# A change to a kernel

A Trainium2 kernel in Tile for eight cores. Each change is traced through the code before it is run; then its result is given, and at the end why.

## The inputs

From the reference program:

~~~python
D_MODEL = 1024
BATCH = 1
SEQ = 1024
DEPTH = 1
HEAD_DIM = 64
A_Q_HEADS = 8
A_KV_HEADS = 2
B_HEADS = 8
D_MIX = (A_Q_HEADS + B_HEADS) * HEAD_DIM
A_Q_W = A_Q_HEADS * HEAD_DIM
A_KV_W = A_KV_HEADS * HEAD_DIM
B_W = B_HEADS * HEAD_DIM
D_IN = A_Q_W + 2 * A_KV_W + 3 * B_W
WINDOW = 128
BLOCK = 128
ROT_DIMS = HEAD_DIM // 4
ROPE_THETA = 500000.0
GRID_W = 64
NA_ROWS_MAX = 8
NA_COLS = 16
N_EXPERTS = 32
TOP_K = 4
D_FF = 1024
SWIGLU_LIMIT = 7.0
SWIGLU_ALPHA = 1.702
MOE_BLOCK = 128
EPS = 1e-5
NEG = -1e30
kernel_name = "hybrid_swa_natten_moe_adaln"
_first_inputs = setup_float32
_narrow_inputs = setup_float32
_drawn_inputs = setup_float32
def setup_float32(seed: int = 0) -> dict:
    key = jax.random.key(0)
    ks = jax.random.split(key, 20)
    f32 = jnp.float32
    nrm = lambda k, shape, sc: jax.random.normal(k, shape, f32) * sc
    return {
        "x": nrm(ks[0], (BATCH, SEQ, D_MODEL), 1.0),
        "c": nrm(ks[1], (BATCH, D_MODEL), 1.0),
        "w_ada": nrm(ks[2], (DEPTH, D_MODEL, 6 * D_MODEL), D_MODEL ** -0.5),
        "b_ada": nrm(ks[3], (DEPTH, 6 * D_MODEL), 0.02),
        "w_in": nrm(ks[4], (DEPTH, D_MODEL, D_IN), D_MODEL ** -0.5),
        "sink": nrm(ks[5], (DEPTH, A_Q_HEADS), 1.0),
        "rpb": nrm(ks[6], (DEPTH, B_HEADS, 2 * NA_ROWS_MAX - 1, 2 * NA_COLS - 1), 0.5),
        "g_out_a": 1.0 + nrm(ks[7], (DEPTH, A_Q_W), 0.02),
        "g_out_b": 1.0 + nrm(ks[8], (DEPTH, B_W), 0.02),
        "w_out": nrm(ks[9], (DEPTH, D_MIX, D_MODEL), D_MIX ** -0.5),
        "w_router": nrm(ks[10], (DEPTH, D_MODEL, N_EXPERTS), D_MODEL ** -0.5),
        "b_router": nrm(ks[11], (DEPTH, N_EXPERTS), 0.01),
        "w_gate_up": nrm(ks[12], (DEPTH, N_EXPERTS, D_MODEL, 2 * D_FF), D_MODEL ** -0.5),
        "b_gate_up": nrm(ks[13], (DEPTH, N_EXPERTS, 2 * D_FF), 0.01),
        "w_down": nrm(ks[14], (DEPTH, N_EXPERTS, D_FF, D_MODEL), D_FF ** -0.5),
        "b_down": nrm(ks[15], (DEPTH, N_EXPERTS, D_MODEL), 0.01),
        "g_final": 1.0 + nrm(ks[16], (D_MODEL,), 0.02),
    }
def setup_float32(seed=0):
    import zlib
    import numpy as np
    out = dict(_first_inputs(seed))
    spreads = {}
    factors = {}
    for name, (base, spread) in spreads.items():
        noise = np.random.default_rng([zlib.crc32(name.encode()), seed]).standard_normal(out[name].shape)
        drawn = base * np.exp(spread * noise) if base else spread * noise
        out[name] = __import__('jax').numpy.asarray(drawn.astype(out[name].dtype))
    for name, factor in factors.items():
        out[name] = (out[name] * factor).astype(out[name].dtype)
    return out
def setup_float32(seed=0):
    out = dict(_narrow_inputs(seed))
    wider = {'sink': 6.69,
     'g_out_a': 3.14,
     'g_out_b': 3.15,
     'b_gate_up': 12.0,
     'b_down': 12.0,
     'g_final': 3.26}
    for name, times in wider.items():
        mean = out[name].mean()
        out[name] = (mean + times * (out[name] - mean)).astype(out[name].dtype)
    return out
def setup_float32(seed=0):
    import zlib
    import numpy as np
    out = dict(_drawn_inputs(seed))
    spreads = {}
    factors = {}
    for name, (base, spread) in spreads.items():
        noise = np.random.default_rng([zlib.crc32(name.encode()), seed]).standard_normal(out[name].shape)
        drawn = base * np.exp(spread * noise) if base else spread * noise
        out[name] = __import__('jax').numpy.asarray(drawn.astype(out[name].dtype))
    for name, factor in factors.items():
        out[name] = (out[name] * factor).astype(out[name].dtype)
    return out
def setup_inputs():
    return {k: jnp.asarray(v).astype(jnp.bfloat16) for k, v in setup_float32(0).items()}
~~~

## The kernel

This version passes the check below. Parts that the changes do not touch are left out, as marked.

~~~python
import numpy as np
import ml_dtypes
import concourse.bass as bass
import concourse.tile as tile
from concourse import mybir
from concourse.kernels.custom_comms.mesh import tile_mesh_allgather_device, tile_mesh_alltoall_device
BF = mybir.dt.bfloat16
F32 = mybir.dt.float32
ALU = mybir.AluOpType
ACTF = mybir.ActivationFunctionType
AX = mybir.AxisListType
RG = [list(range(8))]
NEG = -1e30
P = 128
# ... lines 15 to 20 left out
FP16 = mybir.dt.float16
I32 = mybir.dt.int32
U32 = mybir.dt.uint32
ET = mybir.EngineType
def consts_np():
# ... lines 26 to 28 left out
    cs, sn = np.cos(ang).astype(np.float32), np.sin(ang).astype(np.float32)
# ... lines 30 to 32 left out
    maskA = np.zeros((128, 384), np.float32)
    maskA[:, 0:128] = np.where(k >= q, 0, NEG)
    maskA[:, 256:384] = np.where(k <= q, 0, NEG)
    qq = np.arange(64)
    cst = np.clip(qq - 8, 0, 48)
    D = np.zeros((32, 64, 64), np.float32)
    for kk in range(64):
        for qv in range(64):
            if cst[qv] <= kk < cst[qv] + 16:
                D[kk - qv + 15, kk, qv] = 1.0
# ... lines 43 to 54 stand in the diff
    iota64 = np.tile(np.arange(64, dtype=np.float32), (128, 1))
    rpack = np.concatenate([tokid, trash, iota16, iota64], axis=1)
    R = np.zeros((32, 2, 8, 128), np.float32)
# ... lines 58 to 60 left out
    return (np.ascontiguousarray(f32pack), np.ascontiguousarray(bfpack),
            np.ascontiguousarray(D.reshape(32, 4096).astype(ml_dtypes.bfloat16)),
            np.ascontiguousarray(rpack), np.ascontiguousarray(rpack.astype(np.float16)), np.ascontiguousarray(R.reshape(32, 2048).astype(np.float16)))
# ... lines 64 to 69 left out
def colrow(nc, s, out, col, n):
    for h in range(0, n, 4):
# ... lines 72 to 74 left out
        nc.scalar.copy(out=out[:, h * P:(h + 4) * P], in_=gp[:].rearrange("p a b -> p (a b)"))
def phase_attention(tc, ins, s):
    nc = tc.nc
    cp, wp, ps, big = s.cp, s.wa, s.ps, s.big
    pid = s.pid
    ld, ld2 = nc.sync, nc.scalar
    f32p, bfp, Dt, rpk, rpk16, Rk = consts_np()
    wada = big.tile([P, 8, 6, P], BF, name="wada")
    hT = big.tile([P, 8, 1024], BF, name="hT")
    wqkv = big.tile([P, 8, 384], BF, name="wqkv")
# ... lines 85 to 93 stand in the diff
    Dm = big.tile([P, 4096], BF, name="Dm")
    c8 = cp.tile([8, P], BF, name="c8")
    ld2.dma_start(out=c8[:], in_=ins["c"][0, :].rearrange("(a p) -> a p", p=P))
    cf_t = nc.inline_tensor(f32p, name="cf_tab")
# ... lines 98 to 105 stand in the diff
    nc.scalar.activation(out=ct[:], in_=c8[:], func=ACTF.Exp, scale=-1.0)
    chain = []
    def paced(d, lag):
        if len(chain) >= lag:
            tc.add_manual_dep(d.ins, chain[-lag].ins.name, mybir.DependencyInfo(mybir.DependencyClass.Sync, mybir.DependencyReason.DATA), reason="pace")
        chain.append(d)
    wa_v = ins["w_ada"][0].rearrange("(k p) (s c) -> p k s c", p=P, s=6)
    def load_ada(sec):
        paced(ld.dma_start(out=wada[:, :, sec, :], in_=wa_v[:, :, sec, bass.ds(pid * P, P)]), 3)
# ... lines 115 to 118 left out
    for j in range(8):
        if j % 2 == 0:
            xt = big.tile([P, 2, 1024], BF, name=f"xt{j // 2}", tag=f"xt{j // 2}")
        paced(ld.dma_start(out=xt[:, j % 2, :], in_=ins["x"][0, j * P:(j + 1) * P, :]), 3)
        xts.append(xt[:, j % 2, :])
    win = ins["w_in"]
    kvh = pid // 4
    offs = [pid * 64, pid * 64 + 768, kvh * 64 + 512, pid * 64 + 1280, kvh * 64 + 640, pid * 64 + 1792]
    for g, o_ in enumerate(offs):
# ... lines 128 to 139 stand in the diff
    ld.dma_start(out=gouts[0:4, :], in_=ins["g_out_a"][0, :].rearrange("(a p) -> a p", p=P))
    ld.dma_start(out=gouts[4:8, :], in_=ins["g_out_b"][0, :].rearrange("(a p) -> a p", p=P))
    for sec in range(2, 6):
# ... lines 143 to 164 stand in the diff
    nc.vector.reciprocal(ct2[:], ct1[:])
    ca = wp.tile([8, P], F32, name="ca")
    nc.vector.tensor_mul(ca[:], ct2[:], c8[:])
    cps = ps.tile([P, 8], F32, name="cps", tag="mm")
    nc.tensor.transpose(cps[:], ca[:], identf[0:8, 0:8])
# ... lines 170 to 172 left out
    mod = cp.tile([P, 48], F32, name="mod")
# ... lines 174 to 187 left out
    def mod_use(h):
        s0, s1 = secs[h]
        sl = slice(8 * s0, 8 * s1)
# ... lines 191 to 197 left out
    for j in range(8):
        xt = xts[j]
        tp = ps.tile([P, 8, P], BF, name="tp", tag="tp")
# ... lines 201 to 212 left out
    s.mod, s.sc1 = mod, sc1
# ... lines 214 to 228 left out
    nc.scalar.copy(out=rowb[:], in_=rbp[:])
    gmb = big.tile([P, 1024], F32, name="gmb", tag="xt0")
    scb = big.tile([P, 1024], F32, name="scb", tag="xt1")
    shb = big.tile([P, 1024], F32, name="shb", tag="xt2")
    gT = cp.tile([P, 8], F32, name="gT")
    wr = Dm[:, 3072:3584].bitcast(F32).rearrange("p (k c) -> p k c", k=8)
    wrf = Dm[:, 3584:4096].bitcast(F32).rearrange("p (k c) -> p k c", k=8)
    br = cp.tile([P, 32], F32, name="br")
    def mod_rows():
        mod_use(1)
        nc.vector.tensor_scalar(out=mod[:, 32:40], in0=mod[:, 32:40], scalar1=1.0, scalar2=None, op0=ALU.add)
        mtp = ps.tile([32, P], F32, name="mtp", tag="tp")
        nc.tensor.transpose(mtp[:], mod[:, 16:48], identf)
        mts = big.tile([32, P], F32, name="mts")
# ... lines 243 to 256 stand in the diff
        for half in range(2):
            tb = ps.tile([P, 32, 16], F32, name="tb", tag="mm")
            for kk in range(32):
                for h in range(2):
                    nc.tensor.matmul(tb[64 * h:64 * h + 64, kk, 0:15], lhsT=Dv[:, half * 32 + kk, :], rhs=rpbT[:, :], start=True, stop=True)
            dst0 = T2b[0:64, :].rearrange("p (o k) -> p k o", k=64)
            nc.vector.tensor_scalar(out=dst0[:, half * 32:half * 32 + 32, :], in0=tb[0:64, :, 0:15], scalar1=8.0, scalar2=None, op0=ALU.mult)
# ... lines 264 to 271 stand in the diff
            nc.tensor.matmul(pj[:], lhsT=hT[:, k, j * P:(j + 1) * P], rhs=wq2[:, k, :], start=(k == 0), stop=(k == 7))
        nc.vector.scalar_tensor_tensor(out=qkv[:, j, :], in0=pj[:], scalar=rs[:, j:j + 1], in1=rowb[:], op0=ALU.mult, op1=ALU.add)
        xr = qkv[:, j, 0:256].rearrange("p (g c) -> p g c", g=2)
        t1 = wp.tile([P, 2, 16], F32, name="t1", tag="t1")
        t2 = wp.tile([P, 2, 16], F32, name="t2", tag="t2")
        nc.vector.tensor_mul(t1[:], xr[:, :, 0:16], rope[:, j:j + 1, 0:16].to_broadcast([P, 2, 16]))
        nc.vector.tensor_mul(t2[:, :, 0:8], xr[:, :, 8:16], rope[:, j:j + 1, 16:24].to_broadcast([P, 2, 8]))
        nc.vector.tensor_mul(t2[:, :, 8:16], xr[:, :, 0:8], rope[:, j:j + 1, 24:32].to_broadcast([P, 2, 8]))
        nc.vector.tensor_add(xr[:, :, 0:16], t1[:], t2[:])
    def qk_t(j):
        tq = ps.tile([P, 2, P], BF, name="tq", tag="tp")
# ... lines 283 to 302 stand in the diff
            Sb = SbA[actr[0] % 3]
# ... lines 304 to 357 stand in the diff
             ((A, 6), 7), ((A, 7), 7), ((B, 5), 7), ((B, 6), 7), ((B, 7), 7)]
    q_s, q_x, q_o = [u for u in units], [], []
    tail_x = [True]
    left = [8, 8]
    done_t = -1
    def unit_step():
        nonlocal q_s, q_x, q_o
        if q_s and q_s[0][1] <= done_t:
# ... lines 366 to 381 left out
    for step in range(40):
        if step < 8:
            proj(step)
            if step == 1:
                bias_tables()
            if step == 3:
                mod_part(1)
# ... lines 389 to 412 stand in the diff
    ta = big.tile([P, 1024], F32, name="ta")
    x2 = cp.tile([P, 1024], F32, name="x2")
    s2 = cp.tile([P, 2], F32, name="s2")
    xT = Dm[:, 0:2048].bitcast(F32).rearrange("p (k c) -> p k c", k=8)
    z = big.tile([P, 1024], F32, name="z", tag="xt3")
    for br_ in range(2):
        tp = ps.tile([P, 4, P], BF, name="tp", tag="tp")
        for g in range(4):
            nc.tensor.transpose(tp[:, g, :], orx[br_][:, 2 * g:2 * g + 2, :].rearrange("p r c -> p (r c)"), ident)
# ... lines 422 to 425 left out
    for br_ in range(2):
        for n in range(2):
            sl = slice(n * 512, (n + 1) * 512)
# ... lines 429 to 441 left out
    for n in range(2):
# ... lines 443 to 445 left out
        if n == 0:
            nc.scalar.copy(out=xT[:, 0:4, :], in_=xp[:])
        else:
            nc.vector.tensor_copy(out=xT[:, 4:8, :], in_=xp[:])
    s.x2 = x2
    nc.vector.tensor_mul(z[:, 512:1024], x2[:, 512:1024], scb[:, 512:1024])
    s2s = cp.tile([P, 1], F32, name="s2s")
    nc.gpsimd.tensor_add(s2s[:], s2[:, 0:1], s2[:, 1:2])
    r2 = cp.tile([P, 1], F32, name="r2")
    rsq(nc, wp, s, r2[:], s2s[:], 1.0 / 1024, 1e-5, 1)
# ... lines 456 to 462 stand in the diff
        nc.vector.scalar_tensor_tensor(out=h2[:, sl], in0=z[:, sl], scalar=r2[:], in1=shb[:, sl], op0=ALU.mult, op1=ALU.add)
    h2_half(0)
    L = cp.tile([P, 32], F32, name="L")
    nc.vector.scalar_tensor_tensor(out=L[:], in0=lg[:], scalar=r2[:], in1=br[:], op0=ALU.mult, op1=ALU.add)
# ... lines 467 to 469 left out
    nc.vector.tensor_scalar(out=nv[:], in0=v8[:, 0:1], scalar1=-1.0, scalar2=None, op0=ALU.mult)
# ... lines 471 to 475 left out
    nc.vector.scalar_tensor_tensor(out=gm[:], in0=L[:], scalar=v8[:, 3:4], in1=eL[:], op0=ALU.is_ge, op1=ALU.mult, accum_out=gs[:])
    gr = cp.tile([P, 1], F32, name="gr")
    nc.vector.reciprocal(gr[:], gs[:])
    G = cp.tile([P, 32], F32, name="G")
    nc.vector.tensor_scalar(out=G[:], in0=gm[:], scalar1=gr[:], scalar2=None, op0=ALU.mult)
    tile_mesh_allgather_device(tc, s.Ga[:], G[:], "R p e -> S p R e", replica_groups=RG)
# ... lines 482 to 500 stand in the diff
    Gl = rp.tile([P, 8, 8], F32, name="Gl")
    nc.vector.tensor_copy(out=Gl[:], in_=s.Ga[:, :, bass.ds((s.pid_dve // 2) * 8, 8)])
    Mb = rp.tile([P, 8, 8], BF, name="Mb")
    nc.vector.tensor_scalar(out=Mb[:], in0=Gl[:], scalar1=0.0, scalar2=None, op0=ALU.is_gt)
    pp = ps.tile([P, 8, 8], F32, name="posp", tag="mm")
    nc.tensor.matmul(pp[:], lhsT=s.U, rhs=Mb[:], start=True, stop=False)
    for j in range(7):
        nc.tensor.matmul(pp[:, j + 1:8, :], lhsT=s.ones[:], rhs=Mb[:, j:j + 1, :].to_broadcast([P, 7 - j, 8]), start=False, stop=(j == 6))
    cps = ps.tile([P, 8], F32, name="cntp", tag="mm")
# ... lines 510 to 529 left out
    def counts():
        cnt = rp.tile([P, 8], F32, name="cnt")
        nc.vector.tensor_copy(out=cnt[:], in_=cps[:])
        cnti = cp.tile([1, 32], I32, name="cnti")
        nc.vector.tensor_copy(out=cnti[:, 0:8], in_=cnt[0:1, :])
        nc.vector.tensor_scalar(out=cnti[:, 8:16], in0=cnt[0:1, :], scalar1=1.0, scalar2=512.0, op0=ALU.max, op1=ALU.min)
        c5 = rp.tile([1, 8], F32, name="c5")
        nc.vector.tensor_scalar(out=c5[:], in0=cnt[0:1, :], scalar1=-512.0, scalar2=1.0, op0=ALU.add, op1=ALU.max)
        nc.vector.tensor_scalar(out=cnti[:, 18:26], in0=c5[:], scalar1=512.0, scalar2=None, op0=ALU.min)
        nc.vector.tensor_reduce(out=cnti[:, 16:17], in_=cnt[0:1, 0:3], axis=AX.X, op=ALU.max)
        nc.vector.tensor_reduce(out=cnti[:, 17:18], in_=cnt[0:1, 3:8], axis=AX.X, op=ALU.max)
        ivd = rp.tile([P, 8, 8], F32, name="ivd")
        nc.vector.tensor_tensor(out=ivd[:], in0=s.rpk[:, 0:8].unsqueeze(1).to_broadcast([P, 8, 8]), in1=cnt[:].unsqueeze(2).to_broadcast([P, 8, 8]), op=ALU.is_ge)
        s.cnti, s.ivd = cnti, ivd
    s.counts = counts
def route_part(tc, s, e0, e1, hi=0, mid=None):
    nc = tc.nc
    ps, rp = s.ps, s.rp
    ne = e1 - e0
# ... lines 549 to 573 left out
def phase_moe(tc, ins, s):
    nc = tc.nc
    cp, ps, mp = s.cp, s.ps, s.mp
    bgT = s.bgT
    xgb = s.xgb
    xgT, hid = s.xgT, s.hid
# ... lines 580 to 582 left out
    cs, ns, mxs = [], [], []
    def vals():
        why = "counts of 0/1 masks over 1024 tokens, clamped where they size an access"
        for out, lo, hi, mn, mx in ((cs, 0, 8, 0, 1024), (ns, 8, 16, 1, 512), (mxs, 16, 18, 0, 1024)):
            _, v = nc.values_load_multi_w_load_instructions(s.cnti[0:1, lo:hi], engs, min_val=mn, max_val=mx, skip_runtime_bounds_check_because=why)
# ... lines 588 to 590 left out
    def nest(c, lo, hi, base, fn):
        if lo >= hi:
            return
        with tc.If(c > base + P * lo):
# ... lines 595 to 601 stand in the diff
            col = seg * 4 + ch
            nc.gpsimd.indirect_dma_start(out=b[:], out_offset=None, in_=s.h2all[:, :], in_offset=bass.IndirectOffsetOnAxis(ap=s.idx[:, e, col:col + 1], axis=0), bounds_check=1151, oob_is_err=True)
        return one
    def gather_all(e):
        if e < 8:
            g = gather(e, 0)
            g(0)
            nest(cs[e], 1, 4, 0, g)
    def transp(e, seg):
        def one(ch):
            b = buf(e, seg, ch)
            tp = ps.tile([P, 8, P], BF, name="tp", tag="tp")
            for k in range(8):
                nc.tensor.transpose(tp[:, k, :], b[:, k * P:(k + 1) * P], s.ident)
            nc.vector.tensor_copy(out=xgT[e % 2][:, :, ch * P:(ch + 1) * P], in_=tp[:])
        return one
# ... lines 618 to 624 left out
        for i, eng in enumerate((nc.tensor, nc.scalar, nc.vector)):
# ... lines 626 to 643 left out
    def down(e, seg):
        wgu, wd = s.w(e)
        def one(ch):
            H = hid[e % 2]
            col = seg * 4 + ch
            y = s.wm.tile([P, 1024], BF, name="y", tag="y")
            for n in range(2):
                py = ps.tile([P, 512], F32, name="py", tag="o")
                for m in range(4):
                    nc.tensor.matmul(py[:], lhsT=H[:, m, ch * P:(ch + 1) * P], rhs=wd[:, m, n * 512:(n + 1) * 512], start=(m == 0), stop=(m == 3))
                nc.scalar.mul(out=y[:, n * 512:(n + 1) * 512], in_=py[:], mul=s.gsl[:, e, col:col + 1])
            sc = nc.gpsimd.indirect_dma_start(out=s.part[:, :], out_offset=bass.IndirectOffsetOnAxis(ap=s.idx[:, e, col:col + 1], axis=0), in_=y[:], in_offset=None, compute_op=ALU.add)
            if seg == 0:
                for o_ in scat.setdefault(e, []):
                    tc.declare_no_dep(sc.ins, o_.ins, reason="disjoint rows")
                scat[e].append(sc)
        return one
    route_part(tc, s, 0, 2, mid=vals)
# ... lines 662 to 685 stand in the diff
        ffn(0, ns[0])
        for e in range(8):
            if e + 1 < 8:
# ... lines 689 to 694 stand in the diff
            if e == 2:
                second(0, 3, mxs[0])
        second(3, 8, mxs[1])
    return run
# ... lines 699 to 720 stand in the diff
    st = s.big.tile([P, 1], F32, name="st")
    nc.gpsimd.tensor_add(st[:], s3[:, 0:1], s3[:, 1:2])
    r32 = s.big.tile([P, 1], F32, name="r32")
    rsq(nc, s.big, s, r32[:], st[:], 1.0 / 1024, 1e-5, 1)
# ... lines 725 to 731 stand in the diff
            eng = nc.sync if h == 0 else nc.scalar
            eng.dma_start(out=outs[0][0, h * 512:(h + 1) * 512, n * 512:(n + 1) * 512].rearrange("(r p) n -> p r n", p=P), in_=fall[:, n, 4 * h:4 * h + 4, :])
def kernel(tc, ins, outs):
    nc = tc.nc
    s = K()
    s.pid = nc.sync.partition_id()
    s.pid_dve = nc.vector.partition_id()
# ... lines 739 to 751 stand in the diff
            wgu = pool.tile([P, 8, 1024], BF, name=f"wgu{e}", tag=f"wgu{slot}")
            wd = pool.tile([P, 4, 1024], BF, name=f"wd{e}", tag=f"wd{slot}")
            pieces = []
            for gm in range(2):
                for kh in range(4):
                    pieces.append((wgu[:, 2 * kh:2 * kh + 2, gm * 512:(gm + 1) * 512], ins["w_gate_up"][0, e, 256 * kh:256 * kh + 256, bass.ds(half * 512 + gm * 1024, 512)].rearrange("(k p) n -> p k n", p=P)))
            for kh in range(4):
                pieces.append((wd[:, kh:kh + 1, :], ins["w_down"][0, e, bass.ds(half * 512 + kh * 128, 128), :].rearrange("(k p) n -> p k n", p=P)))
            for o_, i_ in pieces:
                d = nc.sync.dma_start(out=o_, in_=i_)
                if len(prev) >= 3:
                    tc.add_manual_dep(d.ins, prev[-3].ins.name, mybir.DependencyInfo(mybir.DependencyClass.Sync, mybir.DependencyReason.DATA), reason="pace")
                prev.append(d)
            wt[e] = (wgu, wd)
        s.w = lambda e: wt[e]
        s.Ga = cp.tile([P, 8, 32], F32, name="Ga")
        ones = cp.tile([P, P], BF, name="ones")
        nc.gpsimd.memset(ones[:], 1.0)
        s.ones = ones
        s.mhalf = cp.tile([P, 8], F32, name="mhalf")
        nc.gpsimd.memset(s.mhalf[:], -0.5)
# ... lines 773 to 780 stand in the diff
        def late_loads():
            for gm in range(2):
                for e in range(8):
# ... lines 784 to 790 stand in the diff
                nc.sync.dma_start(out=s.part[384 * j:384 * j + 384, :].rearrange("(p a) (b n) -> p (a b) n", p=P, b=2), in_=zz[:].unsqueeze(1).to_broadcast([P, 6, 512]))
            nc.sync.dma_start(out=s.h2all[1024:1152, :].rearrange("p (b n) -> p b n", b=2), in_=zz[:].unsqueeze(1).to_broadcast([P, 2, 512]))
            load_w(0, we, 0)
            load_w(1, we, 1)
        s.late_loads = late_loads
        def bias_gu():
            for gm in range(2):
                bp = s.ps.tile([P, 32], BF, name="bp", tag="tp")
# ... lines 799 to 832 stand in the diff
~~~

## The check

Each version is built for the chip and then run in the instruction-level simulator with its race detector on. The run must end, and the outputs must be finite and agree with the reference within bounds. A version can fail by a data race, a semaphore race, a deadlock, NaN or inf, wrong values, a read of memory that it has not written, or a refusal by the build. The simulator fills memory that was never written with NaN and refuses most reads of bytes that still belong to an earlier tile. Tile gives a tile its slot at its first write; tiles of one tag take their slots in the order in which the code first writes them, while other ready work may be reordered; a deadlock over slots is found when the kernel is built.

## Change 1, to the kernel above

~~~diff
--- before.py
+++ after.py
@@ -43,12 +43,10 @@
             else:
                 D[31, kk, qv] = 1.0
     ident = np.eye(128, dtype=np.float32)
-    sh1 = (q == k + 64).astype(np.float32)
-    sh2 = (q == k - 64).astype(np.float32)
     U = (q < k).astype(np.float32)
     tokid = (np.arange(8)[None, :] * 128 + np.arange(128)[:, None]).astype(np.float32)
     f32pack = np.concatenate([ident, rope], axis=1)
-    bfpack = np.concatenate([ident, maskA, sh1, sh2, U], axis=1).astype(ml_dtypes.bfloat16)
+    bfpack = np.concatenate([ident, U, maskA], axis=1).astype(ml_dtypes.bfloat16)
     slot = tokid.copy()
     trash = 1024 + np.arange(128, dtype=np.float32)[:, None]
     iota16 = np.tile(np.arange(16, dtype=np.float32), (128, 1))
@@ -85,9 +83,8 @@
     wq2 = big.tile([P, 8, 384], BF, name="wq2")
     qkv = big.tile([P, 8, 384], BF, name="qkv")
     qkT = big.tile([P, 2, 1024], BF, name="qkT")
-    vsh = big.tile([P, 7, 64], BF, name="vsh")
     T2b = big.tile([P, 960], BF, name="T2b")
-    T2s = big.tile([P, 512], BF, name="T2s")
+    T2s = big.tile([P, 576], BF, name="T2s")
     SbA = [big.tile([P, 385], F32, name=f"SbA{i}") for i in range(3)]
     rowb = big.tile([P, 384], F32, name="rowb")
     o = [big.tile([P, 8, 64], BF, name=f"o{i}") for i in range(2)]
@@ -98,8 +95,9 @@
     cf = cp.tile([P, 128], F32, name="cf")
     ld2.dma_start(out=cf[:], in_=cf_t[:, 0:128])
     cb_t = nc.inline_tensor(bfp, name="cb_tab")
-    cb = cp.tile([P, 896], BF, name="cb")
-    ld2.dma_start(out=cb[:, 0:128], in_=cb_t[:, 0:128])
+    cb = cp.tile([P, 256], BF, name="cb")
+    maskA = big.tile([P, 384], BF, name="maskA")
+    ld2.dma_start(out=cb[:], in_=cb_t[:, 0:256])
     bada = cp.tile([48, P], BF, name="bada")
     ld2.dma_start(out=bada[:], in_=ins["b_ada"][0, :].rearrange("(a p) -> a p", p=P))
     ct = wp.tile([8, P], F32, name="ct")
@@ -128,12 +126,12 @@
         paced(ld.dma_start(out=wqkv[:, :, g * 64:(g + 1) * 64], in_=win[0, :, bass.ds(o_, 64)].rearrange("(k p) n -> p k n", p=P)), 3)
     rcf = big.tile([P, 256], F32, name="rcf")
     ld2.dma_start(out=rcf[:], in_=cf_t[:, 128:384])
-    ld2.dma_start(out=cb[:, 128:896], in_=cb_t[:, 128:896])
+    ld2.dma_start(out=maskA[:], in_=cb_t[:, 256:640])
     rpbT = cp.tile([32, 15], BF, name="rpbT")
     nc.vector.memset(rpbT[:], NEG)
     with nc.allow_non_contiguous_dma(reason="tiny"):
         ld.dma_start(out=rpbT[0:31, :], in_=ins["rpb"][0, bass.ds(pid, 1), :, :].rearrange("a o m -> m (a o)"))
-    ld.dma_start(out=Dm[0:32, :], in_=nc.inline_tensor(Dt, name="d_tab")[:])
+    paced(ld.dma_start(out=Dm[0:32, :], in_=nc.inline_tensor(Dt, name="d_tab")[:]), 3)
     sinkb = cp.tile([P, 1], BF, name="sinkb")
     ld.dma_start(out=sinkb[:], in_=ins["sink"][0:1, bass.ds(pid, 1)].to_broadcast([P, 1]))
     gouts = cp.tile([8, P], BF, name="gouts")
@@ -143,22 +141,18 @@
         load_ada(sec)
     wo = big.tile([P, 8, 1024], BF, name="wo")
     for k in range(4):
-        ld.dma_start(out=wo[:, 2 * k:2 * k + 2, :], in_=ins["w_out"][0, 256 * k:256 * k + 256, :].rearrange("(r p) n -> p r n", p=P))
-    xown = cp.tile([P, 1024], BF, name="xown")
-    ld.dma_start(out=xown[:], in_=ins["x"][0, bass.ds(pid * P, P), :])
+        paced(ld.dma_start(out=wo[:, 2 * k:2 * k + 2, :], in_=ins["w_out"][0, 256 * k:256 * k + 256, :].rearrange("(r p) n -> p r n", p=P)), 3)
+    xown = big.tile([P, 1024], BF, name="xown")
+    paced(ld.dma_start(out=xown[:], in_=ins["x"][0, bass.ds(pid * P, P), :]), 3)
     wr_bf = big.tile([P, 8, 32], BF, name="wr_bf")
-    ld.dma_start(out=wr_bf[:], in_=ins["w_router"][0].rearrange("(k p) n -> p k n", p=P))
-    br_bf = cp.tile([P, 32], BF, name="br_bf")
+    paced(ld.dma_start(out=wr_bf[:], in_=ins["w_router"][0].rearrange("(k p) n -> p k n", p=P)), 3)
+    br_bf = big.tile([P, 32], BF, name="br_bf")
     ld.dma_start(out=br_bf[:], in_=ins["b_router"][0:1, :].to_broadcast([P, 32]))
-    s.bd = cp.tile([32, 1024], BF, name="bd")
-    ld.dma_start(out=s.bd[:], in_=ins["b_down"][0])
     s.late_loads()
     identf = cf[:]
     rope = rcf[:].rearrange("p (j c) -> p j c", j=8)
     ident = cb[:, 0:128]
-    maskA = cb[:, 128:512]
-    sh1, sh2 = cb[:, 512:640], cb[:, 640:768]
-    s.ident, s.identf, s.U = ident, identf, cb[:, 768:896]
+    s.ident, s.identf, s.U = ident, identf, cb[:, 128:256]
     ct1 = wp.tile([8, P], F32, name="ct1")
     nc.vector.tensor_scalar(out=ct1[:], in0=ct[:], scalar1=1.0, scalar2=None, op0=ALU.add)
     ct2 = wp.tile([8, P], F32, name="ct2")
@@ -243,14 +237,18 @@
         nc.vector.tensor_copy(out=mts[:], in_=mtp[:])
         scr = s.scr
         ld.dma_start(out=scr[:, :], in_=mts[:])
-        for i, dst in enumerate((gmb, shb, scb, s.gfb)):
+        for i, dst in enumerate((gmb, shb, scb)):
             ld.dma_start(out=dst[:], in_=scr[8 * i:8 * i + 8, :].rearrange("(o a) p -> o (a p)", o=1).to_broadcast([P, 1024]))
     def router_prep():
         nc.vector.tensor_mul(wr, wr_bf[:], mod[:, 32:40].unsqueeze(2).to_broadcast([P, 8, 32]))
         nc.vector.tensor_copy(out=wrf, in_=wr_bf[:])
+        bcp = ps.tile([32, 1], F32, name="bcp", tag="mm")
+        for k in range(8):
+            nc.tensor.matmul(bcp[:], lhsT=wrf[:, k, :], rhs=mod[:, 24 + k:25 + k], start=(k == 0), stop=(k == 7))
+        bcs = big.tile([32, 1], F32, name="bcs")
+        nc.vector.tensor_copy(out=bcs[:], in_=bcp[:])
         brp = ps.tile([P, 32], F32, name="brp", tag="mm")
-        for k in range(8):
-            nc.tensor.matmul(brp[:], lhsT=mod[:, 24 + k:25 + k].to_broadcast([P, P]), rhs=wrf[:, k, :], start=(k == 0), stop=(k == 7))
+        nc.tensor.matmul(brp[:], lhsT=bcs[:].to_broadcast([32, P]), rhs=identf[0:32, 0:32], start=True, stop=True)
         nc.vector.tensor_add(br[:], brp[:], br_bf[:])
     def bias_tables():
         Dv = Dm[0:32, :].rearrange("m (k q) -> m k q", q=64)
@@ -264,8 +262,10 @@
             dst1 = T2b[64:128, 64:960].rearrange("p (o k) -> p k o", k=64)
             nc.scalar.mul(out=dst1[:, half * 32:half * 32 + 32, :], in_=tb[64:128, :, 0:14], mul=8.0)
         nc.gpsimd.memset(T2b[64:128, 0:64], 0.0)
-        nc.gpsimd.tensor_copy(out=T2s[0:64, :], in_=T2b[0:64, 192:704])
-        nc.gpsimd.tensor_copy(out=T2s[64:128, :], in_=T2b[64:128, 256:768])
+        nc.gpsimd.memset(T2s[0:64, 512:576], NEG)
+        nc.gpsimd.memset(T2s[64:128, 0:64], NEG)
+        nc.gpsimd.tensor_copy(out=T2s[0:64, 0:512], in_=T2b[0:64, 192:704])
+        nc.gpsimd.tensor_copy(out=T2s[64:128, 64:576], in_=T2b[64:128, 256:768])
     def proj(j):
         pj = ps.tile([P, 384], F32, name="pj", tag="mm")
         for k in range(8):
@@ -283,20 +283,25 @@
         for g in range(2):
             nc.tensor.transpose(tq[:, g, :], qkv[:, j, g * P:(g + 1) * P], ident)
         nc.scalar.copy(out=qkT[:, :, j * P:(j + 1) * P], in_=tq[:])
-    def shifted(a, b):
-        pv = ps.tile([P, 7, 64], F32, name="pv", tag="mm")
-        nc.tensor.matmul(pv[:, a:b, :], lhsT=sh1, rhs=qkv[:, a:b, 320:384], start=True, stop=False)
-        nc.tensor.matmul(pv[:, a:b, :], lhsT=sh2, rhs=qkv[:, a + 1:b + 1, 320:384], start=False, stop=True)
-        nc.vector.tensor_copy(out=vsh[:, a:b, :], in_=pv[:, a:b, :])
     st_u = {}
     actr = [0]
+    def window(u):
+        br_, j = u
+        if br_ == 0:
+            lo, hi = max(0, j - 1), min(7, j + 1)
+            return lo, (hi - lo + 1) * P
+        if 2 <= j <= 5:
+            return j - 2, 576
+        return (0 if j < 2 else 4), 512
     def scores(u):
         br_, j = u
-        S = ps.tile([P, 512], F32, name="S", tag="mm")
+        blk, nk = window(u)
+        hp = slice(64 * br_, 64 * br_ + 64)
+        S = ps.tile([P, 1024], F32, name="S", tag="S")
+        for c0 in range(0, nk, 512):
+            c1 = min(c0 + 512, nk)
+            nc.tensor.matmul(S[:, c0:c1], lhsT=qkT[hp, 0, j * P:(j + 1) * P], rhs=qkT[hp, 1, blk * P + c0:blk * P + c1], start=True, stop=True)
         if br_ == 0:
-            lo, hi = max(0, j - 1), min(7, j + 1)
-            nk = (hi - lo + 1) * P
-            nc.tensor.matmul(S[:, 0:nk], lhsT=qkT[0:64, 0, j * P:(j + 1) * P], rhs=qkT[0:64, 1, lo * P:(hi + 1) * P], start=True, stop=True)
             mo = P if j == 0 else 0
             bias = maskA[:, mo:mo + nk]
             init = nsink[:]
@@ -304,54 +309,48 @@
             actr[0] += 1
             off, ne = 384 - nk, nk + 1
         else:
-            nk = 512
-            for h in range(2):
-                r = 2 * j + h
-                st = min(max(r - 4, 0), 8)
-                nc.tensor.matmul(S[64 * h:64 * h + 64, :], lhsT=qkT[64:128, 0, r * 64:(r + 1) * 64], rhs=qkT[64:128, 1, st * 64:st * 64 + 512], start=True, stop=True)
-            if 2 <= j <= 5:
+            if nk == 576:
                 bias = T2s[:]
             else:
-                r = 2 * j
-                st = min(max(r - 4, 0), 8)
-                bo = (st - r + 7) * 64
+                bo = (2 * blk - 2 * j + 7) * 64
                 bias = T2b[:, bo:bo + 512]
             init = -NEG
-            Sb = wp.tile([P, 512], F32, name="Sb", tag="Sb", bufs=3)
-            off, ne = 0, 512
+            Sb = wp.tile([P, 576], F32, name="Sb", tag="Sb")
+            off, ne = 0, nk
         nm = wp.tile([P, 1], F32, name="nm", tag="nm", bufs=3)
         nc.vector.tensor_tensor_reduce(out=Sb[:, off:off + nk], in0=S[:, 0:nk], in1=bias, scale=-0.125, scalar=init, op0=ALU.add, op1=ALU.min, accum_out=nm[:])
-        Pb = wp.tile([P, 513], BF, name="Pb", tag="Pb", bufs=4)
+        Pb = wp.tile([P, 577], BF, name="Pb", tag="Pb", bufs=4)
         den = wp.tile([P, 1], F32, name="den", tag="den", bufs=4)
         nc.scalar.activation(out=Pb[:, 0:ne], in_=Sb[:, off:off + ne], func=ACTF.Exp, bias=nm[:], scale=-1.0, accum_out=den[:])
         st_u[u] = [nk, Pb, den, None]
+    ctr = [0]
     def ptrans(u):
-        br_, j = u
         nk, Pb, den, _ = st_u[u]
-        pt = ps.tile([P, 4, P], BF, name="pt", tag="tp")
-        for b in range(nk // P):
+        pt = ps.tile([P, 5, P], BF, name="pt", tag="tp")
+        PT = wp.tile([P, 5, P], BF, name="PT", tag="PT", bufs=3)
+        eng = nc.scalar.copy if ctr[0] % 3 == 2 else nc.vector.tensor_copy
+        ctr[0] += 1
+        nf = nk // P
+        for b in range(nf):
             nc.tensor.transpose(pt[:, b, :], Pb[:, b * P:(b + 1) * P], ident)
-        PT = wp.tile([P, 4, P], BF, name="PT", tag="PT", bufs=3)
-        nc.vector.tensor_copy(out=PT[:, 0:nk // P, :], in_=pt[:, 0:nk // P, :])
+        if nk % P:
+            nc.tensor.transpose(pt[0:64, nf, :], Pb[:, nf * P:nf * P + 64], ident)
+        eng(out=PT[:, 0:nf, :], in_=pt[:, 0:nf, :])
+        if nk % P:
+            eng(out=PT[0:64, nf, :], in_=pt[0:64, nf, :])
         st_u[u][3] = PT
     def outp(u):
         br_, j = u
+        blk, nk = window(u)
         nk, Pb, den, PT = st_u[u]
         rd = wp.tile([P, 1], F32, name="rd", tag="rd", bufs=3)
         nc.vector.reciprocal(rd[:], den[:])
         O = ps.tile([P, 64], F32, name="O", tag="o")
-        if br_ == 0:
-            nb = nk // P
-            lo = max(0, j - 1)
-            for b in range(nb):
-                nc.tensor.matmul(O[:], lhsT=PT[:, b, :], rhs=qkv[:, lo + b, 256:320], start=(b == 0), stop=(b == nb - 1))
-        else:
-            for b in range(4):
-                for h in range(2):
-                    r = 2 * j + h
-                    st = min(max(r - 4, 0), 8)
-                    rhs = qkv[:, st // 2 + b, 320:384] if st % 2 == 0 else vsh[:, (st - 1) // 2 + b, :]
-                    nc.tensor.matmul(O[64 * h:64 * h + 64, :], lhsT=PT[:, b, 64 * h:64 * h + 64], rhs=rhs, start=(b == 0), stop=(b == 3))
+        c = 256 + 64 * br_
+        nb = (nk + P - 1) // P
+        for b in range(nb):
+            kp = min(P, nk - b * P)
+            nc.tensor.matmul(O[:], lhsT=PT[0:kp, b, :], rhs=qkv[0:kp, blk + b, c:c + 64], start=(b == 0), stop=(b == nb - 1))
         nc.scalar.mul(out=o[br_][:, j, :], in_=O[:], mul=rd[:])
     A, B = 0, 1
     units = [((A, 0), 1), ((A, 1), 2), ((A, 2), 3), ((B, 0), 3), ((B, 1), 3), ((A, 3), 4), ((B, 2), 4), ((A, 4), 5), ((A, 5), 6), ((B, 3), 6), ((B, 4), 6),
@@ -389,24 +388,21 @@
                 gps = ps.tile([P, 8], BF, name="gps", tag="tp")
                 nc.tensor.transpose(gps[:], gouts[:], ident[0:8, 0:8])
                 nc.vector.tensor_copy(out=gT[:], in_=gps[:])
-            if step == 6:
-                mod_rows()
-        if 2 <= step < 10:
-            qk_t(step - 2)
-            done_t = step - 2
-            if done_t == 4:
-                shifted(0, 4)
-            if done_t == 6:
-                shifted(4, 6)
-            if done_t == 7:
-                shifted(6, 7)
         unit_step()
-        if 6 <= step < 10:
+        if 5 <= step < 10:
             unit_step()
-        if step == 10:
+        if 1 <= step < 9:
+            qk_t(step - 1)
+            done_t = step - 1
+        if step == 9:
+            mod_rows()
+        if step == 11:
             router_prep()
         if not (q_s or q_x or q_o):
             break
+    wps = ps.tile([P, 512], F32, name="wps", tag="o")
+    for r in range(8):
+        nc.tensor.matmul(wps[:], lhsT=ident, rhs=wo[:, 0, 0:512], start=(r == 0), stop=(r == 7))
     so = cp.tile([P, 2], F32, name="so")
     ro2 = cp.tile([P, 2], F32, name="ro2")
     mT = Dm[:, 2048:3072].rearrange("p (k c) -> p k c", k=8)
@@ -456,7 +452,7 @@
     lg = ps.tile([P, 32], F32, name="lg", tag="mm")
     for k in range(8):
         nc.tensor.matmul(lg[:], lhsT=xT[:, k, :], rhs=wr[:, k, :], start=(k == 0), stop=(k == 7))
-    h2 = cp.tile([P, 1024], BF, name="h2")
+    h2 = big.tile([P, 1024], BF, name="h2")
     s.h2 = h2
     def h2_half(n):
         sl = slice(n * 512, (n + 1) * 512)
@@ -482,19 +478,12 @@
     tile_mesh_allgather_device(tc, s.h2all[0:1024, :], h2[:], "R p n -> S (R p) n", replica_groups=RG)
     silu0 = cp.tile([P, 1], F32, name="silu0")
     nc.scalar.activation(out=silu0[:], in_=nv[:], func=ACTF.Silu)
+    s.bias_gu()
     GT = cp.tile([32, P], BF, name="GT")
-    def bdown():
-        Gt = ps.tile([32, P], F32, name="Gt", tag="mm")
-        nc.tensor.transpose(Gt[:], G[:], identf)
-        nc.vector.tensor_copy(out=GT[:], in_=Gt[:])
-        for n in range(2):
-            sl = slice(n * 512, (n + 1) * 512)
-            yb = ps.tile([P, 512], F32, name="yb", tag="o")
-            nc.tensor.matmul(yb[:], lhsT=GT[:], rhs=s.bd[:, sl], start=True, stop=True)
-            zb = s.hid[1][:].rearrange("p a b -> p (a b)").bitcast(F32)[:, sl]
-            nc.vector.tensor_mul(zb, yb[:], s.gfb[:, sl])
-            nc.gpsimd.tensor_add(x2[:, sl], x2[:, sl], zb)
-    s.bdown = bdown
+    Gt = ps.tile([32, P], F32, name="Gt", tag="mm")
+    nc.tensor.transpose(Gt[:], G[:], identf)
+    nc.vector.tensor_copy(out=GT[:], in_=Gt[:])
+    s.GT = GT
 def route_common(tc, s):
     nc = tc.nc
     cp, ps, rp = s.cp, s.ps, s.rp
@@ -595,7 +584,7 @@
             fn(lo)
             nest(c, lo + 1, hi, base, fn)
     def buf(e, seg, ch):
-        return xgb[8 + ch] if seg else xgb[4 * (e % 2) + ch]
+        return xgb[8 + (e % 3)] if seg else xgb[4 * (e % 2) + ch]
     def gather(e, seg):
         def one(ch):
             b = buf(e, seg, ch)
@@ -662,24 +651,28 @@
     gather_all(0)
     gather_all(1)
     route_part(tc, s, 2, 8)
-    s.bdown()
-    s.bias_gu()
-    with tc.If(mxs[0] > 512):
-        route_part(tc, s, 0, 3, hi=1)
-    with tc.If(mxs[1] > 512):
-        route_part(tc, s, 3, 8, hi=1)
+    def second_prep(e0, e1, c):
+        with tc.If(c > 512):
+            route_part(tc, s, e0, e1, hi=1)
+            for e in range(e0, min(e1, e0 + 3)):
+                with tc.If(cs[e] > 512):
+                    gather(e, 1)(0)
     def second(e0, e1, c):
         with tc.If(c > 512):
             for e in range(e0, e1):
                 with tc.If(cs[e] > 512):
                     n2 = nc.values_load(s.cnti[0:1, 18 + e:19 + e], nd, min_val=1, max_val=512)
-                    for ch in range(4):
-                        gather(e, 1)(ch)
-                    for ch in range(4):
-                        transp(e, 1)(ch)
+                    g, t, d = gather(e, 1), transp(e, 1), down(e, 1)
+                    if e >= e0 + 3:
+                        g(0)
+                    t(0)
+                    def more(ch):
+                        g(ch)
+                        t(ch)
+                    nest(cs[e], 1, 4, 512, more)
                     ffn(e, n2)
-                    for ch in range(4):
-                        down(e, 1)(ch)
+                    d(0)
+                    nest(cs[e], 1, 4, 512, d)
     def run():
         transp_all(0)
         gather_all(2)
@@ -689,6 +682,10 @@
                 transp_all(e + 1)
                 ffn(e + 1, ns[e + 1])
             gather_all(e + 3)
+            if e == 0:
+                second_prep(0, 3, mxs[0])
+            if e == 5:
+                second_prep(3, 8, mxs[1])
             d = down(e, 0)
             d(0)
             nest(cs[e], 1, 4, 0, d)
@@ -699,22 +696,28 @@
 def phase_final(tc, ins, outs, s):
     nc = tc.nc
     cp, ps = s.cp, s.ps
+    gfb = s.big.tile([P, 1024], F32, name="gfb")
+    gfin = s.big.tile([P, 1024], BF, name="gfin")
+    bd = s.big.tile([32, 1024], BF, name="bd")
+    nc.sync.dma_start(out=bd[:], in_=ins["b_down"][0])
+    nc.sync.dma_start(out=gfb[:], in_=s.scr[24:32, :].rearrange("(o a) p -> o (a p)", o=1).to_broadcast([P, 1024]))
+    nc.sync.dma_start(out=gfin[:], in_=ins["g_final"][:].unsqueeze(0).to_broadcast([P, 1024]))
     prx = s.big.tile([P, 2, 8, 512], BF, name="prx")
     fall = s.big.tile([P, 2, 8, 512], BF, name="fall")
     x3 = s.big.tile([P, 1024], F32, name="x3")
     s3 = s.big.tile([P, 2], F32, name="s3")
+    wps = ps.tile([P, 512], F32, name="wps", tag="o")
+    for r in range(24):
+        nc.tensor.matmul(wps[:], lhsT=s.ident, rhs=s.ident.unsqueeze(1).to_broadcast([P, 4, P]), start=(r == 0), stop=(r == 23))
     for n in range(2):
         tile_mesh_alltoall_device(tc, prx[:, n], s.part[0:1024, n * 512:(n + 1) * 512], "R (S p) n -> S p R n", replica_groups=RG)
     for n in range(2):
-        if n == 0:
-            wps = ps.tile([P, 512], F32, name="wps", tag="o")
-            for r in range(16):
-                nc.tensor.matmul(wps[:], lhsT=s.ident, rhs=s.gfin[:, 0:512], start=(r == 0), stop=(r == 15))
         yp = ps.tile([P, 512], F32, name="yp", tag="mm")
+        nc.tensor.matmul(yp[:], lhsT=s.GT[:], rhs=bd[:, n * 512:(n + 1) * 512], start=True, stop=False)
         for r in range(8):
-            nc.tensor.matmul(yp[:], lhsT=s.ident, rhs=prx[:, n, r, :], start=(r == 0), stop=(r == 7))
+            nc.tensor.matmul(yp[:], lhsT=s.ident, rhs=prx[:, n, r, :], start=False, stop=(r == 7))
         sl = slice(n * 512, (n + 1) * 512)
-        nc.vector.tensor_mul(x3[:, sl], yp[:], s.gfb[:, sl])
+        nc.vector.tensor_mul(x3[:, sl], yp[:], gfb[:, sl])
         nc.vector.tensor_add(x3[:, sl], x3[:, sl], s.x2[:, sl])
         junk = s.big.tile([P, 512], BF, name=f"junk3{n}")
         nc.scalar.activation(out=junk[:], in_=x3[:, sl], func=ACTF.Square, accum_out=s3[:, n:n + 1])
@@ -725,7 +728,7 @@
     fin = s.big.tile([P, 1024], BF, name="fin")
     for n in range(2):
         sl = slice(n * 512, (n + 1) * 512)
-        nc.vector.scalar_tensor_tensor(out=fin[:, sl], in0=x3[:, sl], scalar=r32[:], in1=s.gfin[:, sl], op0=ALU.mult, op1=ALU.mult)
+        nc.vector.scalar_tensor_tensor(out=fin[:, sl], in0=x3[:, sl], scalar=r32[:], in1=gfin[:, sl], op0=ALU.mult, op1=ALU.mult)
         tile_mesh_allgather_device(tc, fall[:, n], fin[:, sl], "R p n -> S p R n", replica_groups=RG)
     for n in range(2):
         for h in range(2):
@@ -739,13 +742,14 @@
     s.h2all = nc.dram_tensor("h2all", [1152, 1024], BF)
     s.part = nc.dram_tensor("part", [1152, 1024], BF)
     half = s.pid % 2
-    with tc.manual_schedule(engines={ET.PE, ET.Activation, ET.DVE, ET.Pool}), tc.sbuf_pool(name="cp", bufs=1) as cp, tc.psum_pool(name="ps", bufs=2) as ps, tc.sbuf_pool(name="we", bufs=1) as we:
+    with tc.manual_schedule(engines={ET.PE, ET.Activation, ET.DVE, ET.Pool}), tc.sbuf_pool(name="cp", bufs=1) as cp, tc.sbuf_pool(name="we", bufs=1) as we:
         s.cp = cp
         class PS:
             def tile(self, shape, dt, name=None, tag=None):
-                n = {"mm": 4, "tp": 2, "o": 2}[tag]
-                return ps.tile(shape, dt, name=name, tag=tag, bufs=n)
+                n = s.psb[tag]
+                return s.psp.tile(shape, dt, name=name, tag=tag, bufs=n)
         s.ps = PS()
+        s.psb = {"mm": 2, "tp": 2, "o": 2, "S": 1}
         wt = {}
         prev = []
         def load_w(e, pool, slot):
@@ -773,8 +777,6 @@
         s.bgT = cp.tile([P, 2, 32], F32, name="bgT")
         s.rpk = cp.tile([P, 9], F32, name="rpk")
         s.rpk16 = cp.tile([P, 89], FP16, name="rpk16")
-        s.gfb = cp.tile([P, 1024], F32, name="gfb")
-        s.gfin = cp.tile([P, 1024], BF, name="gfin")
         s.scr = nc.dram_tensor("scr", [32, P], F32)
         brs = [cp.tile([32, P], BF, name=f"bgr{gm}") for gm in range(2)]
         _, _, _, rpk, rpk16, Rk = consts_np()
@@ -784,7 +786,6 @@
                     nc.sync.dma_start(out=brs[gm][4 * e:4 * e + 4, :], in_=ins["b_gate_up"][0, e, bass.ds(half * 512 + gm * 1024, 512)].rearrange("(m p) -> m p", p=P))
             nc.sync.dma_start(out=s.rpk[:], in_=nc.inline_tensor(np.ascontiguousarray(rpk[:, 0:9]), name="rpk_tab")[:])
             nc.sync.dma_start(out=s.rpk16[:], in_=nc.inline_tensor(rpk16, name="rpk16_tab")[:])
-            nc.sync.dma_start(out=s.gfin[:], in_=ins["g_final"][:].unsqueeze(0).to_broadcast([P, 1024]))
             zz = s.big.tile([P, 512], BF, name="zz")
             nc.gpsimd.memset(zz[:], 0.0)
             for j in range(3):
@@ -799,34 +800,35 @@
                 nc.tensor.transpose(bp[:], brs[gm][:], s.ident[0:32, 0:32])
                 nc.vector.tensor_copy(out=s.bgT[:, gm, :], in_=bp[:])
         s.bias_gu = bias_gu
-        with tc.sbuf_pool(name="biga", bufs=1) as big, tc.sbuf_pool(name="wa", bufs=2) as wa:
+        with tc.psum_pool(name="psa", bufs=2) as s.psp, tc.sbuf_pool(name="biga", bufs=1) as big, tc.sbuf_pool(name="wa", bufs=2) as wa:
             s.wa = wa
             s.big = big
             phase_attention(tc, ins, s)
-        with tc.sbuf_pool(name="wl", bufs=1, reuse_waits="tile") as wl, tc.sbuf_pool(name="mp", bufs=1, reuse_waits="tile") as mp:
-            s.mp = mp
-            for e in range(2, 5):
-                load_w(e, wl, e)
-            s.xgb = [mp.tile([P, 1024], BF, name=f"xgb{i}") for i in range(8)]
-            s.tmp = [[mp.tile([P, 512], BF, name=f"{nm}{i}") for i in range(2)] for nm in ("g", "u", "t")]
-            for t in s.tmp[1] + s.tmp[2]:
-                nc.scalar.copy(out=t[:], in_=s.h2[:, 0:512])
-            xgT = [mp.tile([P, 8, 512], BF, name=f"xgT{i}") for i in range(2)]
-            hid = [mp.tile([P, 4, 512], BF, name=f"hid{i}") for i in range(2)]
-            s.xgT, s.hid = xgT, hid
-            with tc.sbuf_pool(name="rp", bufs=1, reuse_waits="tile") as rp:
-                s.rp = rp
-                s.Rk = rp.tile([32, 2048], FP16, name="Rk")
-                nc.sync.dma_start(out=s.Rk[:], in_=nc.inline_tensor(Rk, name="rk_tab")[:])
-                route_common(tc, s)
-                s.counts()
-                for e in range(5, 8):
-                    load_w(e, we if e < 7 else wl, e - 5)
-                moe = phase_moe(tc, ins, s)
-            with tc.sbuf_pool(name="wm", bufs=4, reuse_waits="tile") as wm:
-                s.wm = wm
-                s.xgb += [wm.tile([P, 1024], BF, name=f"xgx{i}", bufs=1) for i in range(4)]
-                moe()
-        with tc.sbuf_pool(name="bigc", bufs=1) as big:
-            s.big = big
-            phase_final(tc, ins, outs, s)
+        s.psb = {"mm": 4, "tp": 2, "o": 2}
+        with tc.psum_pool(name="psm", bufs=2) as s.psp:
+            with tc.sbuf_pool(name="wl", bufs=1, reuse_waits="tile") as wl, tc.sbuf_pool(name="mp", bufs=1, reuse_waits="tile") as mp:
+                s.mp = mp
+                for e in range(2, 5):
+                    load_w(e, wl, e)
+                s.xgb = [mp.tile([P, 1024], BF, name=f"xgb{i}") for i in range(8)]
+                s.tmp = [[mp.tile([P, 512], BF, name=f"{nm}{i}") for i in range(2)] for nm in ("g", "u", "t")]
+                for t in s.tmp[1] + s.tmp[2]:
+                    nc.scalar.copy(out=t[:], in_=s.ones[:, 0:1].to_broadcast([P, 512]))
+                xgT = [mp.tile([P, 8, 512], BF, name=f"xgT{i}") for i in range(2)]
+                hid = [mp.tile([P, 4, 512], BF, name=f"hid{i}") for i in range(2)]
+                s.xgT, s.hid = xgT, hid
+                with tc.sbuf_pool(name="rp", bufs=1, reuse_waits="tile") as rp:
+                    s.rp = rp
+                    s.Rk = rp.tile([32, 2048], FP16, name="Rk")
+                    nc.sync.dma_start(out=s.Rk[:], in_=nc.inline_tensor(Rk, name="rk_tab")[:])
+                    route_common(tc, s)
+                    s.counts()
+                    for e in range(5, 8):
+                        load_w(e, we if e < 7 else wl, e - 5)
+                    with tc.sbuf_pool(name="wm", bufs=3, reuse_waits="tile") as wm:
+                        s.wm = wm
+                        s.xgb += [wm.tile([P, 1024], BF, name=f"xgx{i}", bufs=1) for i in range(3)]
+                        phase_moe(tc, ins, s)()
+            with tc.sbuf_pool(name="bigc", bufs=1) as big:
+                s.big = big
+                phase_final(tc, ins, outs, s)
~~~

### Trace

1. Hunks in order.
 - Constants: `bfpack` becomes ident, U, maskA; sh1 and sh2 go.
 - Tiles: `vsh` goes, `T2s` grows to 576, `cb` shrinks to 256, `maskA` becomes a `big` tile.
 - Loads: the Dm, wo, xown and wr_bf loads become `paced`; xown, br_bf and h2 move to `big`; `s.bd` goes.
 - `mod_rows` drops gfb; `router_prep` builds br through `bcp`, `bcs`, `brp`; `bias_tables` adds two memsets.
 - Attention: one score window of up to 576 keys in a two-bank tile under tag "S"; `ptrans` with up to five blocks; `outp` without `vsh`; step order changed; `wps` matmuls.
 - `bias_gu` and the GT transpose move into attention; `bdown` goes.
 - MoE: `buf` uses three second-segment buffers; `second_prep`, `second` and `run` change.
 - Final: gfb, gfin and bd are loaded there; yp gains the GT matmul.
 - Pools: PSUM splits into `psa` and `psm`; `wm` opens inside `rp`.

2. Constants. `cb_t[:, 0:256]` is ident and U; `cb_t[:, 256:640]` is the 384 columns of maskA. `s.U = cb[:, 128:256]` matches. Column counts agree.

3. Does the shared B window cover the right keys?
 - j=0: blk 0, 512 keys; rows 0 and 1 start at row 0. bo = 7*64 = 448, ending at 960, the width of T2b.
 - j=3: blk 1, keys 128 to 703. Row 6 starts at row 2, key 128, so window columns 0:512. Row 7 starts at row 3, key 192, so columns 64:576.
 - j=5: blk 3, keys 384 to 959; row 11 starts at row 7, key 448, columns 64:576.
 - j=7: blk 4, keys 512 to 1023; bo = (8-14+7)*64 = 64, ending at 576.
 `T2s[0:64, 0:512]` and `T2s[64:128, 64:576]` hold the biases; the two memsets put NEG in the other 64 columns. All 576 columns of both halves have a writer. After scale -0.125 a masked entry is +1.25e29, which loses the min, and Exp with scale -1 gives 0. Finite and correct.

4. Is qkT ready when a unit runs? `unit_step` now precedes `qk_t(step - 1)`, so at step s it sees done_t = s-2. B2 reads keys to 575, block 4, threshold 4. B3 reads to 703, block 5, threshold 6. B4 reads to 831, block 6, threshold 6. B5 reads to 959, block 7, threshold 7. Every key block read has been written earlier in program order.

5. PSUM in `psa`: mm 2, tp 2, o 2, S 1 of 4 KiB, which is two banks; 2+2+2+2 = 8. `S[:, 0:512]` and `S[:, 512:576]` are separate matmuls, each in one bank with its own start. VectorE reads 576 columns over both banks; the Trainium skill's page "Advanced Engine Details and Errata" says trn2 can read several banks with one instruction. A and B units use different row halves of the array, but with one S slot the DVE read of one unit lies between their writes. `pt` takes 5*128*2 = 1280 bytes, one bank. No overflow.

6. Does mm at two slots deadlock? Shown mm tiles (pj, tb, bcp, brp, cps, lg, Gt) are each read out right after being filled: `bcs` copies bcp before brp is written; tb half 0 is read before half 1 is needed again. The tiles of lines 174 to 228 and 422 to 445 are not all printed, so their simultaneous use cannot be confirmed.

7. `ptrans` and `outp` with nk=576: nf = 4, four full transposes, then `pt[0:64, 4, :]` from Pb columns 512:576. The copy takes partitions 0:64 only. In `outp`, nb = 5 and the last kp = 64: PT[0:64, 4] against qkv[0:64, blk+4], block 7 at most. The unwritten PT[64:128, 4] is never read. The mixed contraction of 128 and 64 rows accumulates into one O bank. The TensorE page says MATMULs start and complete in program order, and a 64-row tile at row 0 lies inside the previous full array's rows, so these are not two disjoint row tiles. Only b=0 starts.

8. Does the loop reach step 11 before its break? At one score unit per `unit_step`, steps 3 and 4 take one each, steps 5 to 9 two each: 12 of 16 by step 9. Steps 10 to 13 take the last four, so q_s is still filled at the end of step 10. `router_prep` runs at 11, after `mod_rows` at 9, which applies `mod_use(1)` and the +1. The body of `unit_step` is left out in part.

9. `router_prep` algebra: bcp = sum over k of wrf.T times mod column 24+k, [32, 1]. brp = broadcast(bcs).T times the 32 by 32 identity, so every partition gets bcs[n]. This equals the old sum. Operands are F32 in SBUF, outputs in PSUM.

10. Moved tiles. xown and br_bf have their printed use in attention. h2 in `big` is read by the allgather, an access Tile sees before the bytes are reused. The old later reader `s.h2[:, 0:512]` is replaced by `s.ones[:, 0:1]`, memset in `cp`. `brs` is loaded by `late_loads` before `bias_gu` reads it.

11. Removing `bdown` also removes a write of all of hid[1], 1024 F32 = 4 KiB. Did anything rely on it? hid[0] had no such write in the printed passing code and `down` treats both alike through `hid[e % 2]`. Lines 580 to 582 precede uses of engs, nd and scat, all of which need definitions, and ffn is partly unseen. The even experts' buffer thus shows no dependence on such a fill; nothing printed separates the two.

12. bdown arithmetic. Before, x2 gained (GT.T bd)*gfb; now yp starts with that product and is multiplied by gfb before x2 is added. Same sum. GT is in `cp`; bd is loaded before use. `scr[24:32]` holds columns 40:48 of mod, the old fourth destination's rows, written in `mod_rows`. The K=32 matmul starts yp and the eight others add.

13. Second segment. xgb has 8+3 = 11 entries; `8 + (e % 3)` is at most 10. Prep gathers e=0,1,2 into 8,9,10; later e=3,4,5 into 8,9,10, after `second(0, 3, ...)` at e=2. e=6 and 7 gather for themselves after e=3 and 4 are finished. Prep at e=0 precedes second at e=2; prep at e=5 precedes the last second. Chunk conditions `512 + 128*ch` match the tokens that exist.

14. Pools. `rp` stays open while `second_prep` calls route_part, so Rk is alive. `load_w(5..7)` still precedes the readers of slots 0 to 2 in the code, with loads on sync. Printed weights and MoE tiles: 48+72+46+12 KiB plus Rk 4; route_part's tiles are unseen, so no total can be formed. `cp` loses over 13 KiB.

15. Final `wps`: 2-D out of 512 columns with rhs [P, 4, 128]; element counts agree, and ident lives in `cp`. The Trainium skill gives no rule on equal rank. wps is never read and its values are finite. psm has mm 4, tp 2, o 2, eight banks.

16. Weighing. No fault is certain. What remains is unseen mm occupancy with two slots, unseen SBUF space in `rp`, and the rank of the wps operand. The riskiest new access is the 576-column S and T2s read; the second matmul of `scores` and the two NEG memsets close it. The forecast is a pass.

Verdict before the run: it passes the check (chance of passing: 77 in 100).

### Result

The version passed the check.

## Why change 1 passed

A near version deadlocked:

~~~text
concourse.bass_interp.DeadlockException: Deadlock detected!
Core 0, ins I-1308, BassTilePoolBoundary (release boundary of pool biga) from kernel.py::803 deadlocked waiting for instruction I-1372, InstTensorCopy from kernel.py::814 to complete in instruction I-1308
Core 0, ins I-1308, BassTilePoolBoundary (release boundary of pool biga) from kernel.py::803 deadlocked waiting for instruction I-1374, InstTensorCopy from kernel.py::814 to complete in instruction I-1308
Core 0, ins I-1308, BassTilePoolBoundary (release boundary of pool biga) from kernel.py::803 deadlocked waiting for instruction I-5866, BassTileRelease from test.py::544 to start in instruction I-1308
[cut]
~~~

From that version to this one (the hunks that bear on the fault; 2 others are left out):

~~~diff
--- before.py
+++ after.py
@@ -801,32 +801,34 @@
                 nc.vector.tensor_copy(out=s.bgT[:, gm, :], in_=bp[:])
         s.bias_gu = bias_gu
-        with tc.sbuf_pool(name="biga", bufs=1) as big, tc.sbuf_pool(name="wa", bufs=2) as wa:
+        with tc.psum_pool(name="psa", bufs=2) as s.psp, tc.sbuf_pool(name="biga", bufs=1) as big, tc.sbuf_pool(name="wa", bufs=2) as wa:
             s.wa = wa
             s.big = big
             phase_attention(tc, ins, s)
-        with tc.sbuf_pool(name="wl", bufs=1, reuse_waits="tile") as wl, tc.sbuf_pool(name="mp", bufs=1, reuse_waits="tile") as mp:
-            s.mp = mp
-            for e in range(2, 5):
-                load_w(e, wl, e)
-            s.xgb = [mp.tile([P, 1024], BF, name=f"xgb{i}") for i in range(8)]
-            s.tmp = [[mp.tile([P, 512], BF, name=f"{nm}{i}") for i in range(2)] for nm in ("g", "u", "t")]
-            for t in s.tmp[1] + s.tmp[2]:
-                nc.scalar.copy(out=t[:], in_=s.h2[:, 0:512])
-            xgT = [mp.tile([P, 8, 512], BF, name=f"xgT{i}") for i in range(2)]
-            hid = [mp.tile([P, 4, 512], BF, name=f"hid{i}") for i in range(2)]
-            s.xgT, s.hid = xgT, hid
-            with tc.sbuf_pool(name="rp", bufs=1, reuse_waits="tile") as rp:
-                s.rp = rp
-                s.Rk = rp.tile([32, 2048], FP16, name="Rk")
-                nc.sync.dma_start(out=s.Rk[:], in_=nc.inline_tensor(Rk, name="rk_tab")[:])
-                route_common(tc, s)
-                s.counts()
-                for e in range(5, 8):
-                    load_w(e, we if e < 7 else wl, e - 5)
-                with tc.sbuf_pool(name="wm", bufs=3, reuse_waits="tile") as wm:
-                    s.wm = wm
-                    s.xgb += [wm.tile([P, 1024], BF, name=f"xgx{i}", bufs=1) for i in range(3)]
-                    phase_moe(tc, ins, s)()
-        with tc.sbuf_pool(name="bigc", bufs=1) as big:
-            s.big = big
-            phase_final(tc, ins, outs, s)
+        s.psb = {"mm": 4, "tp": 2, "o": 2}
+        with tc.psum_pool(name="psm", bufs=2) as s.psp:
+            with tc.sbuf_pool(name="wl", bufs=1, reuse_waits="tile") as wl, tc.sbuf_pool(name="mp", bufs=1, reuse_waits="tile") as mp:
+                s.mp = mp
+                for e in range(2, 5):
+                    load_w(e, wl, e)
+                s.xgb = [mp.tile([P, 1024], BF, name=f"xgb{i}") for i in range(8)]
+                s.tmp = [[mp.tile([P, 512], BF, name=f"{nm}{i}") for i in range(2)] for nm in ("g", "u", "t")]
+                for t in s.tmp[1] + s.tmp[2]:
+                    nc.scalar.copy(out=t[:], in_=s.ones[:, 0:1].to_broadcast([P, 512]))
+                xgT = [mp.tile([P, 8, 512], BF, name=f"xgT{i}") for i in range(2)]
+                hid = [mp.tile([P, 4, 512], BF, name=f"hid{i}") for i in range(2)]
+                s.xgT, s.hid = xgT, hid
+                with tc.sbuf_pool(name="rp", bufs=1, reuse_waits="tile") as rp:
+                    s.rp = rp
+                    s.Rk = rp.tile([32, 2048], FP16, name="Rk")
+                    nc.sync.dma_start(out=s.Rk[:], in_=nc.inline_tensor(Rk, name="rk_tab")[:])
+                    route_common(tc, s)
+                    s.counts()
+                    for e in range(5, 8):
+                        load_w(e, we if e < 7 else wl, e - 5)
+                    with tc.sbuf_pool(name="wm", bufs=3, reuse_waits="tile") as wm:
+                        s.wm = wm
+                        s.xgb += [wm.tile([P, 1024], BF, name=f"xgx{i}", bufs=1) for i in range(3)]
+                        phase_moe(tc, ins, s)()
+            with tc.sbuf_pool(name="bigc", bufs=1) as big:
+                s.big = big
+                phase_final(tc, ins, outs, s)
~~~

The rule comes from the message and the code: a pool cannot be released until the last reader of its tiles has finished, so no reader may itself have to wait for that release, as one that writes a tile of a later pool on the same bytes does. Change 1 moves h2 from `cp` to `big`, whose pool `biga` closes after `phase_attention`; in the kernel before the change, h2 lay in `cp`, which stays open to the end, so a later read was harmless.

The near version kept `nc.scalar.copy(out=t[:], in_=s.h2[:, 0:512])` after `biga` had closed. In its message the release boundary of pool `biga`, I-1308 at kernel.py::803, waits for I-1372 and I-1374 at kernel.py::814. Counted from the hunk header, 803 is the `with` that opens `biga` and 814 is that copy. The copies stand behind the boundary and write `mp` tiles, so they in turn cannot run before it; that reverse wait is likely, since the printed part does not show it. I-5866, a BassTileRelease, is likely the release of h2, which depends on the same readers.

The passing version fills the same tiles from `s.ones[:, 0:1].to_broadcast([P, 512])`. `ones` is a `cp` tile set by memset, so no printed reader of h2 is left outside `biga`. A build-time deadlock gives no program for a chip.

The trace in hindsight. The forecast was right. Step 10 decided it: it puts h2 in `big` and sees the later reader replaced by `s.ones`, though it does not spell out the release boundary, and step 16 ranks the 576-column read as riskier. One statement in step 10 is false: "xown and br_bf have their printed use in attention"; for xown only the tile and its load are printed, no reader. Steps 6, 8 and 14 rest partly on left-out lines: the unprinted mm tiles, the body of `unit_step` and `route_part`. The pass settles the two mm slots, the space in `rp` and the rank of the wps operand.

To carry over. When a tile moves into a pool that closes earlier, list every reader of it in code order and check that none, a dummy fill included, stands after the pool's close and itself has to wait for the pool's release, as one that writes a tile of a later pool on the same bytes does.
